# A change to a kernel

A Trainium2 kernel in Tile. Each change is traced through the code before it is run; then its result is given, and at the end why.

## The inputs

From the reference program:

~~~python
D_MODEL = 1024
BATCH = 1
SEQ = 256
DEPTH = 2
HGRN_WIDTH = D_MODEL // 2
HGRN_HEAD_DIM = 128
HGRN_HEADS = HGRN_WIDTH // HGRN_HEAD_DIM
HGRN_CHUNK = 64
HGRN_PROJ = 4 * HGRN_WIDTH
RWKV_WIDTH = D_MODEL // 2
RWKV_HEAD_DIM = 64
RWKV_HEADS = RWKV_WIDTH // RWKV_HEAD_DIM
RWKV_DECAY_LORA = 64
RWKV_AAA_LORA = 64
RWKV_GATE_LORA = 128
RWKV_LN_EPS = 64e-5
RWKV_PROJ = 3 * RWKV_WIDTH + RWKV_DECAY_LORA + RWKV_AAA_LORA + RWKV_GATE_LORA
AR_PROJ = HGRN_PROJ + RWKV_PROJ
ATTN_HEADS = 8
ATTN_HEAD_DIM = D_MODEL // ATTN_HEADS
MOBA_BLOCK = 256
MOBA_TOPK = 3
MOBA_QCHUNK = 64
ROPE_THETA = 10000.0
D_FF = 4 * D_MODEL
PLE_DIM = 256
N_EVEN = (DEPTH + 1) // 2
N_ODD = DEPTH // 2
NORM_EPS = 1e-6
DEPTH_2 = 1
CHUNK = 64
D_MIX = D_MODEL
C_CONV = D_MIX // 4
CONV_WIDTH = 31
N_HEADS = 8
HEAD_DIM = 64
D_ATT = N_HEADS * HEAD_DIM
D_Q_LAT = 256
D_KV_LAT = 128
IDX_HEADS = 8
IDX_DIM = 64
TOPK_MAX = 256
Q_BLOCK = 128
C_POOL = D_MIX // 4
POOL_WINDOWS = (2, 4, 8, 16)
N_GROUPS = 4
def setup_inputs(seed=0):
    out = dict(first_inputs(seed))
    for name, value in second_inputs(seed + 1).items():
        if name != "x":
            out[name + "_2"] = value
    return out
def setup_inputs(seed=0):
    import zlib
    import numpy as np
    out = dict(_drawn_inputs(seed))
    spreads = {}
    factors = {'hgrn_lb': 3.672,
     'hgrn_onorm': 2.802,
     'rwkv_w2': 8.0,
     'rwkv_a2': 3.958,
     'rwkv_kk': 8.0,
     'rwkv_ka': 2.883,
     'rwkv_ln_w': 3.048,
     'rwkv_ln_b': 6.899,
     'q_norm': 8.0,
     'k_norm': 8.0,
     'norm1_g_2': 8.0,
     'conv_b_2': 8.0,
     'conv_ln_g_2': 8.0,
     'conv_ln_b_2': 8.0,
     'q_norm_g_2': 8.0,
     'kv_norm_g_2': 8.0,
     'w_uq_2': 3.973,
     'w_uk_2': 3.839,
     'pool_scale_2': 7.923,
     'norm2_g_2': 6.173,
     'router_g_b_2': 8.0,
     'router_e_b_2': 8.0}
    for name, (base, spread) in spreads.items():
        noise = np.random.default_rng([zlib.crc32(name.encode()), seed]).standard_normal(out[name].shape)
        drawn = base * np.exp(spread * noise) if base else spread * noise
        out[name] = jnp.asarray(drawn.astype(out[name].dtype))
    for name, factor in factors.items():
        out[name] = (out[name] * factor).astype(out[name].dtype)
    return out
~~~

## The kernel

This version passes the check below. Parts that the changes do not touch are left out, as marked.

~~~python
from contextlib import ExitStack
import numpy as np
import concourse.bass as bass
import concourse.tile as tile
from concourse import mybir
from concourse._compat import with_exitstack
F32 = mybir.dt.float32
F32R = mybir.dt.float32r
U8 = mybir.dt.uint8
BF16 = mybir.dt.bfloat16
I32 = mybir.dt.int32
AF = mybir.ActivationFunctionType
ALU = mybir.AluOpType
AX = mybir.AxisListType
PSUM = bass.MemoryType.PSUM
S = 256
D = 1024
KT = 8
# ... lines 19 to 22 left out
def _layout_cols():
    o = 0
    for name, n in (("attn_norm0", 8), ("attn_norm1", 8), ("mlp_norm0", 8), ("mlp_norm1", 8), ("mu", 14),
                    ("w0", 4), ("a0", 4), ("k_k", 4), ("k_a", 4), ("r_k", 4), ("lb", 12), ("norm1_g", 8),
                    ("norm2_g", 8), ("cq_g", 2), ("conv_k", 62), ("conv_b", 2), ("conv_ln_g", 2),
                    ("conv_ln_b", 2), ("pool_scale", 2), ("c", 8)):
        COLS[name] = (o, n)
        o += n
    return o
NCOLS = _layout_cols()
@with_exitstack
def tile_body(ctx, tc, a, out, stop=None, dbg=None):
    nc = tc.nc
    V, A, G, T = nc.vector, nc.scalar, nc.gpsimd, nc.tensor
    mult, add, sub, amax = ALU.mult, ALU.add, ALU.subtract, ALU.max
    const = ctx.enter_context(tc.tile_pool(name="const", bufs=1))
    keep = ctx.enter_context(tc.tile_pool(name="keep", bufs=1))
    wpool = []
# ... lines 41 to 51 stand in the diff
    x = keep.tile([128, 2, D], F32, name="x")
    for tb in range(2):
        nc.sync.dma_start(x[:, tb, :], a["x"][tb * 128:(tb + 1) * 128, :])
    ident = const.tile([128, 128], F32, name="ident")
    nc.scalar.dma_start(ident, a["ident"])
    cols = const.tile([128, NCOLS], F32, name="cols")
    nc.scalar.dma_start(cols, a["cols"])
    ones = const.tile([128, 128], F32, name="ones")
    G.memset(ones, 1.0)
    mhalf = const.tile([128, 16], F32, name="mhalf")
    G.memset(mhalf, -0.5)
    def col(name, i=0, n=1):
        o, _ = COLS[name]
        return cols[:, o + i:o + i + n]
    def row_bcast(pool, name, src, n):
        t = pool.tile([128, n], F32, name=name)
        nc.scalar.dma_start(t, src.partition_broadcast(128))
        return t
    def slab(src, k, n):
        t = wpool[-1].tile([128, k, n], F32, name="w", tag="w", padded_shape=[128, 2048 // n, n])
# ... lines 72 to 79 stand in the diff
    def split_rows(src, k, n):
        t = slab(src, k, n)
        kk = max(1, k // 2)
        res = []
        for k0 in range(0, k, kk):
            hi, lo = split_tile(t[:, k0:k0 + kk, :], kk, n)
            res += [(hi[:, i, :], lo[:, i, :]) for i in range(kk)]
        return res
    def split_cols(src, n):
        t = slab(src, KT, n)
        return [split_tile(t[:, :, c:c + 128], KT, 128) for c in range(0, n, 128)]
    def mm3(p, lhs, rhs, start, stop):
        T.matmul(p, lhs[0], rhs[0], start=start, stop=False)
        T.matmul(p, lhs[1], rhs[0], start=False, stop=False)
        T.matmul(p, lhs[0], rhs[1], start=False, stop=stop)
    def split(dst, i, src, scale=None, bias=None):
        if scale is None:
            A.copy(dst[0], src)
            V.tensor_tensor(dst[1], src, dst[0], sub)
        else:
            A.activation(dst[0], src, AF.Copy, scale=scale)
            V.scalar_tensor_tensor(dst[1], src, scale, dst[0], op0=mult, op1=sub)
    def pair(name):
        return (w0.tile([128, KT, S], F32R, name=name + "h"), w0.tile([128, KT, S], F32R, name=name + "l"))
    def rsqrt_small(outap, inap, scale, eps):
        n = inap.shape[-1]
        G.tensor_scalar(outap, inap, scale, eps, op0=mult, op1=add)
        G.tensor_tensor(outap, outap, mhalf[:, :n], ALU.pow)
    def token_rstd(name):
        ss = w0.tile([128, 2], F32, name="ss", bufs=2)
        rs = keep.tile([128, 2], F32, name=name)
        for tb in range(2):
            junk = w0.tile([128, D], BF16, name="junk")
            A.activation(junk, x[:, tb, :], AF.Square, accum_out=ss[:, tb:tb + 1])
        rsqrt_small(rs, ss, 1.0 / D, EPS)
        return rs, ss
    def transpose_tokens(src, dst, kts, evac):
        for k0 in range(0, len(kts), 2):
            p = psb()
            for i, kt in enumerate(kts[k0:k0 + 2]):
                for tb in range(2):
                    T.transpose(p[:, i * 256 + tb * 128:i * 256 + tb * 128 + 128], src(tb, kt), ident)
            for i, kt in enumerate(kts[k0:k0 + 2]):
                evac(kt, p[:, i * 256:(i + 1) * 256])
    def alt(i):
        return A if i % 2 else V
    def scaled(i, dst, src, s):
        if i % 2:
            A.activation(dst, src, AF.Copy, scale=s)
        else:
            V.tensor_scalar(dst, src, s, None, op0=mult)
    def plain(i, dst, src):
        if i % 2:
            A.copy(dst, src)
        else:
            V.tensor_copy(dst, src)
    def x_to_features(gain):
        xT = pair("xT")
        def ev(kt, p):
            split((xT[0][:, kt, :], xT[1][:, kt, :]), kt, p, None if gain is None else gain[:, kt:kt + 1])
        transpose_tokens(lambda tb, kt: x[:, tb, kt * 128:(kt + 1) * 128], xT, list(range(KT)), ev)
# ... lines 141 to 147 left out
    def dense_tok(act, nkt, src, ncol, consume):
        for n0 in range(0, ncol, 1024):
# ... lines 150 to 152 left out
            for k0 in range(0, nkt, ks):
                w = split_rows(src[k0 * 128:(k0 + ks) * 128, n0:n0 + nn], ks, nn)
# ... lines 155 to 164 left out
            for h in range(nn // 512):
                for tb in range(2):
                    consume(tb, n0 // 512 + h, acc[tb, h])
    def dense_tok1(act, nkt, src, consume):
        acc = [psa(), psa()]
        for k0 in range(0, nkt, 4):
            w = slab(src[k0 * 128:(k0 + 4) * 128, :], 4, 512)
            for i in range(4):
                for tb in range(2):
                    T.matmul(acc[tb], act[:, k0 + i, tb * 128:(tb + 1) * 128], w[:, i, :],
                             start=(k0 + i == 0), stop=(k0 + i == nkt - 1))
        for tb in range(2):
            consume(tb, 0, acc[tb])
    def residual(tb, h, p):
        xs = x[:, tb, h * 512:(h + 1) * 512]
        V.tensor_tensor(xs, xs, p, add)
# ... lines 181 to 186 stand in the diff
            return R.tile(shape, F32, name=name, tag="r4", bufs=17)
        def h4(shape, name):
            return R.tile(shape, F32, name=name, tag="h4", bufs=8)
        cst = R.tile([128, 642], F32, name="c0")
        nc.scalar.dma_start(cst, a["c0"])
        maskE, maskL, scan0, hind = (cst[:, 0:256], cst[:, 256:384], cst[:, 384:640], cst[:, 640:642])
        lvl = R.tile([128, 15 * 128], U8, name="lvl")
        lvf = wpool[-1].tile([128, 15 * 128], F32, name="lvf", tag="w")
        nc.scalar.dma_start(lvf, a["lvl"])
        V.tensor_copy(lvl, lvf)
        ones64 = R.tile([128, 128], F32, name="ones64")
        G.memset(ones64, 0.0)
        for h in range(2):
            G.memset(ones64[h * 64:(h + 1) * 64, h * 64:(h + 1) * 64], 1.0)
        lora = r4([128, 2, 512], "lora")
        nc.scalar.dma_start(lora, a["lora"].rearrange("p (s n) -> p s n", s=2))
        g2w = R.tile([128, 512], F32, name="g2w")
        nc.scalar.dma_start(g2w, a["rwkv_g2"])
        rows = row_bcast(R, "rows0", a["rows0"], 1536)
        onorm, ln_w, ln_b = rows[:, 0:512], rows[:, 512:1024], rows[:, 1024:1536]
        omu = R.tile([128, 14], F32, name="omu")
        V.tensor_scalar(omu, col("mu", 0, 14), -1.0, 1.0, op0=mult, op1=add)
        hw0 = R.tile([128, 8], F32, name="hw0")
        V.tensor_scalar(hw0, col("w0", 0, 8), 0.5, None, op0=mult)
        ka2 = R.tile([128, 8], F32, name="ka2")
        V.tensor_scalar(ka2[:, 0:4], col("k_a", 0, 4), 0.5, None, op0=mult)
        V.tensor_scalar(ka2[:, 4:8], col("k_a", 0, 4), -0.5, 1.0, op0=mult, op1=add)
        rkind = R.tile([128, 4, 2], F32, name="rkind")
# ... lines 215 to 218 left out
        lt = R.tile([128, 4, 8], F32, name="lt")
# ... lines 220 to 225 left out
        rs, _ = token_rstd("rs0")
        xn = [r4([128, D], f"xn{tb}") for tb in range(2)]
        for tb in range(2):
            V.tensor_scalar(xn[tb], x[:, tb, :], rs[:, tb:tb + 1], None, op0=mult)
        hT = w0.tile([128, KT, S], F32, name="hT0", tag="xTh")
        transpose_tokens(lambda tb, kt: xn[tb][:, kt * 128:(kt + 1) * 128], hT, list(range(KT)),
                         lambda kt, p: scaled(kt, hT[:, kt, :], p, col("attn_norm0", kt)))
        def proj(c0, use, ps):
            w = slab(a["w_in_ar"][:, c0:c0 + 256], KT, 256)
            for i in range(2):
                p = ps()[:, 0:256]
                mm_feat(p, w, hT, KT, i * 128)
                use(i, p)
        def shifted(dst, p, t):
            e = RW.tile([128, S + 1], F32, name="ext")
# ... lines 241 to 243 left out
        wa = R.tile([128, S], F32, name="wa")
        gd = R.tile([128, S], F32, name="gd")
# ... lines 246 to 264 left out
        for j2 in range(2):
            sq = RW.tile([128, 2, S], F32, name="sq", tag="t2", bufs=4)
# ... lines 267 to 281 left out
        V.tensor_scalar(ta, ta, 0.5, 0.5, op0=mult, op1=add)
# ... lines 283 to 287 left out
        tot = R.tile([128, 8, 2], F32, name="tot")
# ... lines 289 to 295 left out
        pc = R.tile([128, 4], F32, name="pc")
# ... lines 297 to 302 left out
        for m in range(2):
            for h in range(2):
# ... lines 305 to 309 left out
                bd.append(t)
# ... lines 311 to 313 left out
        rh = r4([128, 4, S], "rh")
        V.tensor_tensor(rh, rx, eL, mult)
        V.tensor_tensor(rx, rx, kp, mult)
        bon = R.tile([128, 2, 8], F32, name="bon")
# ... lines 318 to 324 left out
        for m in range(2):
            f = RW.tile([128, 4, 128], F32, name="bkf", tag="t2", bufs=4)
# ... lines 327 to 338 left out
        for b in range(2):
# ... lines 340 to 351 left out
            for j in range(4):
                js = slice(2 * j, 2 * j + 2)
                for m in range(2):
                    p = psb()
                    for h in range(2):
                        for q, r in enumerate((al, rh)):
# ... lines 358 to 367 left out
        for l in range(1, 7):
            for b in range(2):
                for hh in range(2):
                    hs = slice(4 * hh, 4 * hh + 4)
                    Wm = RW.tile([128, 4, 128], F32, name="Wm", bufs=3)
# ... lines 373 to 405 left out
        Sbd = R.tile([128, 4, 128], F32, name="Sbd")
        G.memset(Sbd[0:64, :, 64:128], 0.0)
        G.memset(Sbd[64:128, :, 0:64], 0.0)
        for b in range(2):
            bs = slice(b * 128, b * 128 + 128)
            X = RW.tile([128, 512], F32, name="X", tag="t2", bufs=4)
            SA = RW.tile([128, 512], F32, name="SA", tag="t2", bufs=4)
# ... lines 413 to 438 left out
            for j in range(4):
                if b:
                    T.matmul(py[:, j * 128:(j + 1) * 128], rh[:, j, bs], Sbd[:, j, :], start=True, stop=False,
# ... lines 442 to 447 left out
            st = RW.tile([128, 8, 4], F32, name="st")
            y = RW.tile([128, 512], F32, name="y", tag="t2", bufs=4)
            y2 = RW.tile([128, 512], F32, name="y2", tag="t2", bufs=4)
# ... lines 451 to 482 left out
        for j2 in range(2):
            def useq(i, p):
                th = RW.tile([128, S], F32, name="th")
                A.activation(th, p, AF.Tanh, scale=0.5)
                V.scalar_tensor_tensor(q[:, 2 * j2 + i, :], th, 1.0, p, op0=add, op1=mult)
# ... lines 488 to 492 left out
        def useg(tb, h, p):
            th = RW.tile([128, 512], F32, name="thg", tag="t2", bufs=4)
            A.activation(th, p, AF.Tanh, scale=0.5)
            V.scalar_tensor_tensor(hg[:, tb, :], th, 1.0, p, op0=add, op1=mult)
            G.tensor_tensor(hg[:, tb, :], hg[:, tb, :], onorm, mult)
        dense_tok1(hT, KT, a["w_in_ar"][:, 1024:1536], usev)
        dense_tok1(hT, KT, a["w_in_ar"][:, 1536:2048], useg)
        ST = h4([128, 2, 4, 128], "ST")
        STx = R.tile([128, 4, 128], F32, name="STx")
# ... lines 502 to 548 left out
        for b in range(2):
# ... lines 550 to 555 left out
            st = RW.tile([128, 4, 2], F32, name="hst")
            o = RW.tile([128, 512], F32, name="ho", tag="t2", bufs=4)
# ... lines 558 to 569 left out
        es.close()
    def ffn(l):
        rs, _ = token_rstd(f"rsf{l}")
        rs2 = keep.tile([128, 2], F32, name=f"rsf2{l}")
        G.tensor_tensor(rs2, rs, rs, mult)
# ... lines 575 to 577 left out
        def up(j):
# ... lines 579 to 582 left out
            mm_feat3(p, wu.pop(j), xT, KT)
            r = work.tile([128, S], F32, name="relu")
            A.activation(r, p, AF.Relu)
            u = work.tile([128, S], F32, name="u")
            uh = work.tile([128, S], F32R, name="uh", bufs=3)
            ul = work.tile([128, S], F32R, name="ul", bufs=3)
# ... lines 589 to 592 left out
        def down(j):
            if j % 2 == 0:
                for i, w in enumerate(split_rows(a["w_down"][l][j * 128:(j + 2) * 128, :], 2, 1024)):
                    wd[j + i] = w
            w, (uh, ul) = wd.pop(j), us.pop(j)
            for tb in range(2):
                ts = slice(tb * 128, tb * 128 + 128)
                for h in range(2):
                    hs = slice(h * 512, h * 512 + 512)
                    mm3(acc[tb][h], (uh[:, ts], ul[:, ts]), (w[0][:, hs], w[1][:, hs]), j == 0, j == 31)
        up(0)
        for j in range(32):
            if j < 31:
                up(j + 1)
            down(j)
        for h in range(2):
# ... lines 609 to 619 stand in the diff
        ss = work.tile([128, 2, 2], F32, name="pss")
        rh = keep.tile([128, 2], F32, name=f"rh{l}")
        for tb in range(2):
            for h in range(2):
                p = psb()
                for k in range(2):
                    T.matmul(p, pT[:, k, tb * 128:(tb + 1) * 128], w[:, k, h * 512:(h + 1) * 512],
                             start=(k == 0), stop=(k == 1))
                junk = work.tile([128, 512], BF16, name="junk2")
                A.activation(junk, p, AF.Square, accum_out=ss[:, tb, h:h + 1])
                V.tensor_tensor(pg[:, tb, h * 512:(h + 1) * 512], p, gr[:, h * 512:(h + 1) * 512], mult)
# ... lines 631 to 636 stand in the diff
            A.activation(th, p, AF.Tanh, scale=0.5)
            V.scalar_tensor_tensor(th, th, 1.0, pg[:, tb, h * 512:(h + 1) * 512], op0=add, op1=mult)
            xs = x[:, tb, h * 512:(h + 1) * 512]
            V.scalar_tensor_tensor(xs, th, rh[:, tb:tb + 1], xs, op0=mult, op1=add)
        dense_tok(xT, KT, a["ple_gate"][l], D, gate)
    def attention(oT):
        es = ctx.enter_context(ExitStack())
        R = es.enter_context(tc.tile_pool(name="R1", bufs=1))
        RW = es.enter_context(tc.tile_pool(name="R1w", bufs=3))
        rot = R.tile([128, 2, 2, 64], F32, name="rot")
        nc.scalar.dma_start(rot, a["rot"].rearrange("p (a b f) -> p a b f", a=2, b=2))
        cm = R.tile([128, 128], F32, name="cm")
        nc.scalar.dma_start(cm, a["causal"])
        gains = row_bcast(R, "gains", a["qkn"], 256)
        tab = R.tile([128, 2, 2, 2, 128], F32, name="tab")
        for m in range(2):
# ... lines 653 to 659 left out
        rs, ss = token_rstd("rs1")
        epsx = R.tile([128, 2], F32, name="epsx")
        G.tensor_scalar(epsx, ss, EPS / D, EPS * EPS, op0=mult, op1=add)
        xT = x_to_features(col("attn_norm1", 0, 8))
        v = R.tile([128, 2, D], F32, name="v")
        qk = {}
        rr = R.tile([128, 2, 2, 8], F32, name="rr")
        def usev(tb, h, p):
            A.activation(v[:, tb, h * 512:(h + 1) * 512], p, AF.Copy, scale=rs[:, tb:tb + 1])
        def useqk(m, half):
            def use(tb, _, p):
                sq = RW.tile([128, 512], F32, name="sq", bufs=2)
# ... lines 672 to 676 left out
                d = qk[m, tb, half] = R.tile([128, 512], F32, name="qk", bufs=6)
# ... lines 678 to 688 left out
        def head(h):
# ... lines 690 to 695 left out
            t = RW.tile([128, 512], F32, name="qkT")
# ... lines 697 to 701 left out
            e = RW.tile([128, 384], F32, name="e")
            st = RW.tile([128, 12], F32, name="ast")
# ... lines 704 to 720 left out
            eT = RW.tile([128, 384], F32, name="eT")
# ... lines 722 to 724 left out
            T.matmul(p[:, 128:256], v[:, 1, hs], eT[:, 256:384], start=False, stop=True, skip_group_check=True)
            split((oT[0][:, h, :], oT[1][:, h, :]), h, p[:, 0:256])
        dense_tok(xT, KT, a["w_qkv"][:, 2048:3072], 1024, usev)
        for half in range(2):
            for m in range(2):
                o = m * 1024 + half * 512
                dense_tok(xT, KT, a["w_qkv"][:, o:o + 512], 512, useqk(m, half))
            for h in range(4):
                head(4 * half + h)
        es.close()
    def modulation(R):
        th = R.tile([128, 8], F32, name="cth")
        cond = R.tile([128, 8, 32], F32, name="cond")
        A.activation(th, col("c", 0, 8), AF.Tanh, scale=0.5)
        V.scalar_tensor_tensor(th, th, 1.0, col("c", 0, 8), op0=add, op1=mult)
        V.tensor_scalar(cond, th[:, :, None].to_broadcast([128, 8, 32]), 0.5, None, op0=mult)
# ... lines 741 to 765 stand in the diff
        return mc.rearrange("p g (s h) i -> p (g s) (h i)", s=2), gates, part
    def second(R, mcf, gates, yT):
# ... lines 768 to 773 stand in the diff
        nc.scalar.dma_start(smallw, a["smallw"])
        w_uq = smallw[:, 0:1024].rearrange("p (k n) -> p k n", k=2)
        w_uk, w_uv = smallw[:, 1024:1536], smallw[:, 1536:2048]
        pool_w = smallw[:, 2048:2304].rearrange("p (i n) -> p i n", i=2)
        c2 = R2.tile([128, 128 + 512], F32, name="c2")
        nc.scalar.dma_start(c2, a["c2"])
# ... lines 780 to 802 stand in the diff
        G.memset(kib[0:64, 1, :], 0.0)
        def use0(i, p):
            if i == 0:
                A.copy(ck, p)
            else:
                V.tensor_copy(kib[0:64, 0, :], p[0:64, :])
                V.tensor_copy(kib[64:128, 1, :], p[64:128, :])
        proj(0, use0)
        qi = R2.tile([128, 4, S], F32, name="qi")
        for j2 in range(2):
            proj(256 + 256 * j2, lambda i, p: plain(i, qi[:, 2 * j2 + i, :], p))
        wf8 = R2.tile([8, S], F32, name="wf8")
        proj(1792, lambda i, p: V.tensor_scalar(wf8, p[0:8, :], 512.0 ** -0.5, None, op0=mult), 1)
        p = psb()
        for tb in range(2):
            T.transpose(p[:, tb * 8:tb * 8 + 8], wf8[:, tb * 128:(tb + 1) * 128], ident[0:8, 0:8])
        wit = R2.tile([128, 2, 8], F32, name="wit")
        V.tensor_copy(wit, p[:, 0:16].rearrange("p (b h) -> p b h", b=2))
        sel = []
        for b in range(2):
            nk = 128 * (b + 1)
            sc = R2.tile([128, nk], F32, name=f"sc{b}")
            for j in range(4):
# ... lines 826 to 828 left out
                rel = RW.tile([128, 2, 256], F32, name="rel")
# ... lines 830 to 837 left out
            for r in range(8):
                m8 = RW.tile([128, 8], F32, name="m8")
# ... lines 840 to 842 left out
            sel.append(sc)
        cg = t2([128, 2, S], "cg")
        csq = t2([128, 2, S], "csq")
# ... lines 846 to 849 left out
        rq = R2.tile([128, 2], F32, name="rq")
        p = psb()
        for tb in range(2):
# ... lines 853 to 857 left out
        qT = R2.tile([128, 4, S], F32, name="qT")
# ... lines 859 to 863 left out
        for tb in range(2):
            T.transpose(p[:, tb * 128:(tb + 1) * 128], ck[:, tb * 128:(tb + 1) * 128], ident)
        ks = R2.tile([128, 4], F32, name="ks")
        for tb in range(2):
            junk = RW.tile([128, 128], BF16, name="kj")
            A.activation(junk, p[:, tb * 128:(tb + 1) * 128], AF.Square, accum_out=ks[:, tb:tb + 1])
        rsqrt_small(ks[:, 2:4], ks[:, 0:2], 1.0 / 128, EPS)
        kn = R2.tile([128, 2, 128], F32, name="kn")
        for tb in range(2):
            V.scalar_tensor_tensor(kn[:, tb, :], p[:, tb * 128:(tb + 1) * 128], ks[:, 2 + tb:3 + tb], kvg, op0=mult, op1=mult)
        p = psb()
        for tb in range(2):
            T.transpose(p[:, tb * 128:(tb + 1) * 128], kn[:, tb, :], ident)
        ckT = R2.tile([128, S], F32, name="ckT")
        A.copy(ckT, p[:, 0:256])
        kbd = []
        for j in range(4):
            t = t2([128, 2, S], f"kbd{j}")
            kbd.append(t)
# ... lines 883 to 888 left out
        vv = R2.tile([128, 2, 512], F32, name="vv")
# ... lines 890 to 893 left out
        for j in range(4):
            e = RW.tile([128, 2, 384], F32, name="de")
            for b in range(2):
# ... lines 897 to 901 left out
                st = RW.tile([128, 8], F32, name="dst")
# ... lines 903 to 912 left out
            for i in range(2):
# ... lines 914 to 916 left out
                eT = RW.tile([128, 384], F32, name="deT")
# ... lines 918 to 924 left out
        u = R2.tile([128, 2, 30 + S], F32, name="u")
        G.memset(u[:, :, 0:30], 0.0)
        av = t2([128, 2, S], "av")
        proj(1024, lambda i, p: A.copy(av[:, i, :], p))
        def useg(i, p):
            th = RW.tile([128, S], F32, name="cgt")
            A.activation(th, p, AF.Tanh, scale=0.5)
            V.scalar_tensor_tensor(u[:, i, 30:], th, 1.0, av[:, i, :], op0=add, op1=mult)
        proj(1280, useg)
        ckh = R2.tile([128, 2, 31], F32, name="ckh")
        V.tensor_scalar(ckh, col("conv_k", 0, 62).rearrange("p (i w) -> p i w", i=2), 0.5, None, op0=mult)
        cv = t2([128, 2, S], "cv")
# ... lines 937 to 942 left out
        hln = R2.tile([128, 4], F32, name="hln")
# ... lines 944 to 946 left out
        for tb in range(2):
            for i in range(2):
                T.transpose(p[:, tb * 256 + i * 128:tb * 256 + (i + 1) * 128], cv[:, i, tb * 128:(tb + 1) * 128], ident)
        ct = t2([128, 2, 256], "ct")
        bs_ = R2.tile([128, 2, 6], F32, name="bns")
        mv = R2.tile([128, 2, 4], F32, name="mv")
        for tb in range(2):
# ... lines 954 to 957 left out
        for tb in range(2):
# ... lines 959 to 963 left out
        for i in range(2):
            yh = RW.tile([128, S], F32, name="yh")
            th = RW.tile([128, S], F32, name="cgt")
            V.tensor_scalar(yh, p[:, i * 256:(i + 1) * 256], hln[:, i:i + 1], hln[:, 2 + i:3 + i], op0=mult, op1=add)
            A.activation(th, yh, AF.Tanh)
            V.scalar_tensor_tensor(yh, th, 1.0, yh, op0=add, op1=mult)
            split((yT[0][:, i, :], yT[1][:, i, :]), i, yh)
        pe = R2.tile([128, 2, 16 + S], F32, name="pe")
        s2 = R2.tile([128, 2, 16 + S], F32, name="s2")
        s4 = R2.tile([128, 2, 16 + S], F32, name="s4")
        G.memset(pe[:, :, 0:16], 0.0)
        proj(1536, lambda i, p: plain(i, pe[:, i, 16:], p))
        G.memset(s2[:, :, 0:16], 0.0)
        G.memset(s4[:, :, 0:16], 0.0)
        G.tensor_tensor(s2[:, :, 1:], pe[:, :, 1:], pe[:, :, 0:15 + S], add)
        G.tensor_tensor(s4[:, :, 2:], s2[:, :, 2:], s2[:, :, 0:14 + S], add)
        G.tensor_tensor(s2[:, 1, 4:], s4[:, 1, 4:], s4[:, 1, 0:12 + S], add)
        G.tensor_copy(s2[64:128, 0, :], s4[64:128, 0, :])
        G.tensor_copy(s4[64:128, 1, :], s2[64:128, 1, :])
        G.tensor_tensor(s2[64:128, 1, 8:], s4[64:128, 1, 8:], s4[64:128, 1, 0:8 + S], add)
        pm = t2([128, 2, S], "pm")
        G.tensor_tensor(pm, s2[:, :, 16:], pinv, mult)
        G.tensor_tensor(pm, pm, pe[:, :, 16:], sub)
        for i in range(2):
            p = psb()
# ... lines 989 to 995 stand in the diff
        return es, mixres
    def moe(R, mcf, gates):
        es = ctx.enter_context(ExitStack())
        R3 = es.enter_context(tc.tile_pool(name="R3", bufs=1))
        RW = es.enter_context(tc.tile_pool(name="R3w", bufs=2))
        gs = R3.tile([128, 8], F32, name="gs3")
        V.scalar_tensor_tensor(gs, mcf[:, 4, :], 1.0, col("norm2_g", 0, 8), op0=add, op1=mult)
        sh = mcf[:, 3, :]
        c3 = R3.tile([128, 36 + 128 + 128 + 32 + 32], F32, name="c3")
        nc.scalar.dma_start(c3, a["c3"])
        iota, tri, base32, gbase = c3[:, 0:128], c3[:, 128:256], c3[:, 256:288], c3[:, 288:320]
        rb = row_bcast(R3, "rb", a["router_b"], 36)
        rw = R3.tile([128, 8, 36], F32, name="rw")
        nc.scalar.dma_start(rw, a["router_w"].rearrange("(k p) n -> p k n", p=128))
        rs, _ = token_rstd("rs3")
        xn = R3.tile([128, 2, D], F32, name="xn3")
        for tb in range(2):
            V.tensor_scalar(xn[:, tb, :], x[:, tb, :], rs[:, tb:tb + 1], None, op0=mult)
        hT = w0.tile([128, KT, S], F32, name="hT3", tag="xTh")
        def affine(i, dst, p, kt):
            if i % 2:
                A.activation(dst, p, AF.Identity, scale=gs[:, kt:kt + 1], bias=sh[:, kt:kt + 1])
            else:
                V.tensor_scalar(dst, p, gs[:, kt:kt + 1], sh[:, kt:kt + 1], op0=mult, op1=add)
        transpose_tokens(lambda tb, kt: xn[:, tb, kt * 128:(kt + 1) * 128], hT, list(range(KT)),
                         lambda kt, p: affine(kt, hT[:, kt, :], p, kt))
        lg = R3.tile([128, 2, 36], F32, name="lg")
        p = psb()
        for tb in range(2):
            for k in range(KT):
                T.matmul(p[:, tb * 36:tb * 36 + 36], hT[:, k, tb * 128:(tb + 1) * 128], rw[:, k, :],
                         start=(k == 0), stop=(k == KT - 1))
        V.tensor_tensor(lg, p[:, 0:72].rearrange("p (b n) -> p b n", b=2), rb[:, None, :].to_broadcast([128, 2, 36]), add)
        dump("lg", lg)
        s1 = R3.tile([128, 2, 8], F32, name="s1")
        t4 = R3.tile([128, 2, 4], F32, name="t4")
        go = R3.tile([128, 2, 4], F32, name="go")
        el = R3.tile([128, 2, 8], F32, name="el")
        t32 = R3.tile([128, 2, 32], F32, name="t32")
        oh = R3.tile([128, 2, 2, 8], F32, name="oh")
        cs = R3.tile([128, 2, 8], F32, name="cs")
        OH = R3.tile([128, 2, 2, 32], F32, name="OH")
        M = R3.tile([128, 2, 32], F32, name="M")
        bc = lambda ap, n: ap.to_broadcast([128, 2, n])
        def first_max(dst, src, mx, n):
            V.tensor_reduce(mx, src, AX.X, amax)
            V.tensor_tensor(dst, src, bc(mx, n), ALU.is_equal)
# ... lines 1043 to 1058 left out
        gt = R3.tile([128, 2, 2], F32, name="gt3")
# ... lines 1060 to 1073 left out
        rk = R3.tile([128, 3, 32], F32, name="rk")
        V.tensor_copy(rk, p[:, 0:96].rearrange("p (b n) -> p b n", b=3))
        over = R3.tile([128, 2, 32], F32, name="over")
        slot = R3.tile([128, 2, 2], F32, name="slot")
        V.tensor_tensor(t32, rk[:, 0:2, :], base32[:, None, :].to_broadcast([128, 2, 32]), add)
        for r in range(1, 8):
            V.tensor_scalar(over, rk[:, 0:2, :], 32.0 * r, 992.0, op0=ALU.is_ge, op1=mult)
            V.tensor_tensor(t32, t32, over, add)
        for k in range(2):
            V.tensor_tensor(over, t32, OH[:, :, k, :], mult)
            V.tensor_reduce(slot[:, :, k:k + 1], over, AX.X, add)
        dump("slot", slot)
        dump("gt", gt)
        cmax = R3.tile([128, 9], F32, name="cmax")
        cint = R3.tile([128, 1], I32, name="cint")
        V.tensor_reduce(cmax[:, 0:1], rk[:, 2, :], AX.X, amax)
        for r in range(1, 8):
            V.tensor_scalar(cmax[:, r:r + 1], cmax[:, 0:1], 32.0 * r, None, op0=ALU.is_gt)
        V.tensor_reduce(cmax[:, 8:9], cmax[:, 1:8], AX.X, add)
        V.tensor_copy(cint, cmax[:, 8:9])
        more = R3.tile([128, 4], F32, name="more")
        V.tensor_scalar(more, slot.rearrange("p b k -> p (b k)"), -1024.0, None, op0=add)
# ... lines 1096 to 1101 stand in the diff
            o2 = RW.tile([128, 2, 128], F32, name="o2")
            for tb in range(2):
                c0, c1 = sl[:, 2 * tb:2 * tb + 1], sl[:, 2 * tb + 1:2 * tb + 2]
                V.tensor_scalar(oo[:, tb, :], iota, c0, None, op0=ALU.is_equal)
                V.scalar_tensor_tensor(oo[:, tb, :], iota, c1, oo[:, tb, :], op0=ALU.is_equal, op1=add)
                V.tensor_scalar(og[:, tb, :], iota, c0, gt[:, tb, 0:1], op0=ALU.is_equal, op1=mult)
                V.tensor_scalar(o2[:, tb, :], iota, c1, gt[:, tb, 1:2], op0=ALU.is_equal, op1=mult)
                V.tensor_tensor(og[:, tb, :], og[:, tb, :], o2[:, tb, :], add)
            xg = RW.tile([128, 8, 128], F32, name="xg")
            for k0 in range(0, 8, 4):
                p = psb()
                for i in range(4):
                    for tb in range(2):
                        T.matmul(p[:, i * 128:(i + 1) * 128], xn[:, tb, (k0 + i) * 128:(k0 + i + 1) * 128], oo[:, tb, :],
                                 start=(tb == 0), stop=(tb == 1))
                for i in range(4):
                    affine(i, xg[:, k0 + i, :], p[:, i * 128:(i + 1) * 128], k0 + i)
            hp = []
# ... lines 1120 to 1127 stand in the diff
                hp.append(p)
            th = RW.tile([128, 512], F32, name="mth")
            A.activation(th, hp[0], AF.Tanh, scale=0.5)
            V.scalar_tensor_tensor(th, th, 1.0, hp[0], op0=add, op1=mult)
            V.scalar_tensor_tensor(th, th, 0.5, hp[1], op0=mult, op1=mult)
            p = psb()
            for i in range(4):
                T.transpose(p[:, i * 128:(i + 1) * 128], th[:, i * 128:(i + 1) * 128], ident)
            ht = RW.tile([128, 4, 128], F32, name="ht")
            A.copy(ht, p.rearrange("p (i s) -> p i s", i=4))
            p = psb()
            for tb in range(2):
                T.transpose(p[:, tb * 128:(tb + 1) * 128], og[:, tb, :], ident)
            ogT = RW.tile([128, 256], F32, name="ogT")
            A.copy(ogT, p[:, 0:256])
# ... lines 1143 to 1150 stand in the diff
                y = RW.tile([128, 512], F32, name="y3")
                A.copy(y, p)
                for tb in range(2):
                    T.matmul(acc[tb][h], ogT[:, tb * 128:(tb + 1) * 128], y, start=first, stop=last)
# ... lines 1155 to 1166 stand in the diff
        rounds = nc.values_load(cint[0:1, 0:1], min_val=0, max_val=7)
        with tc.If(rounds > 0):
            with tc.For_i(0, rounds, 1):
                with tc.For_i(0, 32, 4) as e0:
                    acc = [[psa() for h in range(2)] for tb in range(2)]
                    es4 = bass.ds(e0, 4)
                    group(more, a["exp_w1"][es4], a["exp_w3"][es4], a["exp_w2"][es4], acc, True, True)
# ... lines 1174 to 1225 stand in the diff
    def fcol(v):
        return np.ascontiguousarray(v.reshape(-1, 128).T)
    mu = g["rwkv_mu"][0]
    parts = {
        "attn_norm0": fcol(g["attn_norm"][0]), "attn_norm1": fcol(g["attn_norm"][1]),
        "mlp_norm0": fcol(g["mlp_norm"][0]), "mlp_norm1": fcol(g["mlp_norm"][1]),
        "mu": fcol(np.concatenate([mu[1536:1792], mu[512:1024], mu[0:512], mu[1024:1536]])),
        "w0": fcol(g["rwkv_w0"][0]), "a0": fcol(g["rwkv_a0"][0]), "k_k": fcol(g["rwkv_kk"][0]),
        "k_a": fcol(g["rwkv_ka"][0]), "r_k": fcol(g["rwkv_rk"][0]),
        "lb": np.ascontiguousarray(g["hgrn_lb"].reshape(3, 4, 128).transpose(2, 1, 0)).reshape(128, 12),
        "norm1_g": fcol(g["norm1_g_2"][0]), "norm2_g": fcol(g["norm2_g_2"][0]), "cq_g": fcol(g["q_norm_g_2"][0]),
        "conv_k": np.ascontiguousarray(g["conv_k_2"][0].reshape(31, 2, 128).transpose(2, 1, 0)).reshape(128, 62),
        "conv_b": fcol(g["conv_b_2"][0]), "conv_ln_g": fcol(g["conv_ln_g_2"][0]),
        "conv_ln_b": fcol(g["conv_ln_b_2"][0]), "pool_scale": fcol(g["pool_scale_2"][0]), "c": fcol(g["c_2"][0]),
    }
    d = {"x": g["x"][0], "cols": np.concatenate([parts[n] for n in COLS], 1)}
# ... lines 1242 to 1259 left out
    d["ple_proj"], d["ple_norm"], d["ple_gate"] = g["ple_proj"], g["ple_norm"], g["ple_gate"]
# ... lines 1261 to 1271 left out
    d["w_z"] = np.concatenate([w[:, 768:896], ki, ki, w[:, 896:1408], w[:, 512:768], w[:, 0:512], w[:, 1480:1736],
                               w[:, 1472:1480], np.zeros((D, 120), f)], 1)
# ... lines 1274 to 1286 left out
    d["router_w"] = np.concatenate([g["router_g_w_2"][0], g["router_e_w_2"][0].reshape(D, 32)], 1)
# ... lines 1288 to 1292 left out
    d["final_g"] = g["final_g_2"]
    return d
def kernel(**inputs):
# ... lines 1296 to 1301 left out
    for name, v in host(inputs).items():
        v = np.ascontiguousarray(v)
        arrays[f"in_{name}_dram"] = v
        args[name] = nc.dram_tensor(f"in_{name}_dram", v.shape, _mybir.dt.from_np(v.dtype), kind="ExternalInput").ap()
    out = nc.dram_tensor("out_0_dram", (S, D), F32, kind="ExternalOutput").ap()
# ... lines 1307 to 1309 left out
    return r.results[0]["out_0_dram"].reshape(1, S, D)
~~~

## The check

Each version is built for the chip and then run in the instruction-level simulator with its race detector on. The run must end, and the outputs must be finite and agree with the reference within bounds. A version can fail by a data race, a semaphore race, a deadlock, NaN or inf, wrong values, a read of memory that it has not written, or a refusal by the build. The simulator fills memory that was never written with NaN and refuses most reads of bytes that still belong to an earlier tile. Tile gives a tile its slot at its first write; tiles of one tag take their slots in the order in which the code first writes them, while other ready work may be reordered; a deadlock over slots is found when the kernel is built.

## Change 1, to the kernel above

~~~diff
--- before.py
+++ after.py
@@ -41,11 +41,13 @@
     wsp = []
     w0 = ctx.enter_context(tc.tile_pool(name="w0", bufs=1))
     pa = ctx.enter_context(tc.tile_pool(name="pa", bufs=4, space=PSUM))
-    pb = ctx.enter_context(tc.tile_pool(name="pb", bufs=4, space=PSUM))
+    ppool = []
     def psa():
         return pa.tile([128, 512], F32, name="acc")
     def psb():
-        return pb.tile([128, 512], F32, name="pb")
+        return ppool[0].tile([128, 512], F32, name="pb")
+    def psf():
+        return ppool[1].tile([128, 512], F32, name="pf")
     def dump(name, ap):
         if dbg is not None and name in dbg:
             nc.sync.dma_start(dbg[name], ap)
@@ -72,8 +74,8 @@
         nc.sync.dma_start(t, src.rearrange("(k p) n -> p k n", p=128))
         return t
     def split_tile(src, k, n):
-        hi = wsp[-1].tile([128, k, n], F32R, name="whi", padded_shape=[128, 1024 // n, n])
-        lo = wsp[-1].tile([128, k, n], F32R, name="wlo", padded_shape=[128, 1024 // n, n])
+        t = wsp[-1].tile([128, 2, k, n], F32R, name="s", tag="s", padded_shape=[128, 2, 1024 // n, n])
+        hi, lo = t[:, 0], t[:, 1]
         A.copy(hi, src)
         V.tensor_tensor(lo, src, hi, sub)
         return hi, lo
@@ -181,6 +183,7 @@
     def mixer0(aT):
         es = ctx.enter_context(ExitStack())
         wpool.append(es.enter_context(tc.tile_pool(name="wp0", bufs=3)))
+        ppool.append(es.enter_context(tc.tile_pool(name="pb0", bufs=4, space=PSUM)))
         R = es.enter_context(tc.tile_pool(name="R0", bufs=1))
         RW = es.enter_context(tc.tile_pool(name="R0w", bufs=2))
         def r4(shape, name):
@@ -609,11 +612,10 @@
             for tb in range(2):
                 xs = x[:, tb, h * 512:(h + 1) * 512]
                 V.scalar_tensor_tensor(xs, acc[tb][h], rs2[:, tb:tb + 1], xs, op0=mult, op1=add)
-    def ple(l):
+    def ple_rows(l):
         pT = work.tile([128, 2, S], F32, name="pT")
         nc.scalar.dma_start(pT, a["pT"][l].rearrange("(k p) t -> p k t", p=128))
-        w = wf.tile([128, 2, D], F32, name="wf", tag="wf")
-        nc.sync.dma_start(w, a["ple_proj"][l].rearrange("(k p) n -> p k n", p=128))
+        w = slab(a["ple_proj"][l], 2, D)
         gr = work.tile([128, D], F32, name="rowb", bufs=1)
         nc.scalar.dma_start(gr, a["ple_norm"][l].partition_broadcast(128))
         pg = work.tile([128, 2, D], F32, name="pg", bufs=1)
@@ -631,6 +633,9 @@
         G.tensor_tensor(rh, ss[:, :, 0], ss[:, :, 1], add)
         rsqrt_small(rh, rh, 1.0 / D, EPS)
         G.tensor_scalar(rh, rh, 0.5, None, op0=mult)
+        return pg, rh
+    def ple(l, rows):
+        pg, rh = rows
         xT = x_to_features(None)
         def gate(tb, h, p):
             th = work.tile([128, 512], F32, name="th")
@@ -741,25 +746,25 @@
         mc = R.tile([128, 3, 4, 4], F32, name="mc")
         gates = [R.tile([128, D], F32, name=f"gate{n}") for n in range(2)]
         def part(g):
-            mb = R.tile([128, 512], F32, name="mb")
+            mb = R.tile([128, 512], F32, name="mb", bufs=2)
             for q in range(4):
                 nc.scalar.dma_start(mb[32 * q:32 * q + 32], a["mod_b"][g * 2048 + q * 512:g * 2048 + q * 512 + 512].partition_broadcast(32))
-            p = psb()
+            p = psf()
             for k in range(KT):
-                w = wf.tile([128, 2048], F32, name="wf", tag="wf")
+                w = wm.tile([128, 2048], F32, name="wm", tag="w")
                 nc.sync.dma_start(w, a["mod_w"][k * 128:(k + 1) * 128, g * 2048:(g + 1) * 2048])
                 for q in range(4):
                     T.matmul(p[32 * q:32 * q + 32, :], cond[:, k, :], w[:, q * 512:(q + 1) * 512],
                              start=(k == 0), stop=(k == KT - 1))
             V.tensor_tensor(mb, p, mb, add)
-            p = psb()
+            p = psf()
             for i in range(4):
                 T.transpose(p[:, i * 128:(i + 1) * 128], mb[:, i * 128:(i + 1) * 128], ident)
             V.tensor_copy(mc[:, g], p.rearrange("p (i q r) -> p q i r", i=4, q=4)[:, :, :, 0])
             for n, (gg, q0) in enumerate(((1, 0), (2, 2))):
                 for i in range(2):
                     if gg == g:
-                        p = psb()
+                        p = psf()
                         T.matmul(p, ident[:, 32 * (q0 + i):32 * (q0 + i) + 1].to_broadcast([128, 128]), mb,
                                  start=True, stop=True)
                         A.copy(gates[n][:, i * 512:(i + 1) * 512], p)
@@ -768,6 +773,8 @@
         es = ctx.enter_context(ExitStack())
         R2 = es.enter_context(tc.tile_pool(name="R2", bufs=1))
         RW = es.enter_context(tc.tile_pool(name="R2w", bufs=2))
+        def t2(shape, name):
+            return R2.tile(shape, F32, name=name, tag="t2", bufs=9)
         gs = R2.tile([128, 8], F32, name="gs")
         V.scalar_tensor_tensor(gs, mcf[:, 1, :], 1.0, col("norm1_g", 0, 8), op0=add, op1=mult)
         smallw = R2.tile([128, 2304], F32, name="smallw")
@@ -780,23 +787,23 @@
         dmask, pinv = c2[:, 0:128], c2[:, 128:640].rearrange("p (i t) -> p i t", i=2)
         kvg = row_bcast(R2, "kvg", a["kv_g"], 128)
         rs, _ = token_rstd("rs2")
-        xn = [wf.tile([128, D], F32, name="xnw", tag="wf") for tb in range(2)]
-        for tb in range(2):
-            V.tensor_scalar(xn[tb], x[:, tb, :], rs[:, tb:tb + 1], None, op0=mult)
+        xn = {}
+        for h in range(2):
+            for tb in range(2):
+                t = xn[tb, h] = t2([128, 2, S], "xn").rearrange("p a b -> p (a b)")
+                V.tensor_scalar(t, x[:, tb, h * 512:(h + 1) * 512], rs[:, tb:tb + 1], None, op0=mult)
         hT = pair("xT")
         def ev(kt, p):
             t = RW.tile([128, S], F32, name="hf")
             V.tensor_scalar(t, p, gs[:, kt:kt + 1], mcf[:, 0, kt:kt + 1], op0=mult, op1=add)
             split((hT[0][:, kt, :], hT[1][:, kt, :]), kt, t)
-        transpose_tokens(lambda tb, kt: xn[tb][:, kt * 128:(kt + 1) * 128], None, list(range(KT)), ev)
+        transpose_tokens(lambda tb, kt: xn[tb, kt // 4][:, kt % 4 * 128:(kt % 4 + 1) * 128], None, list(range(KT)), ev)
         def proj(c0, use, n=2):
             w = split_cols(a["w_z"][:, c0:c0 + 128 * n], 128 * n)
             for i in range(n):
                 p = psb()[:, 0:256]
                 mm_feat3(p, w[i], hT, KT)
                 use(i, p)
-        def t2(shape, name):
-            return R2.tile(shape, F32, name=name, tag="t2", bufs=9)
         ck = R2.tile([128, S], F32, name="ck")
         kib = t2([128, 2, S], "kib")
         G.memset(kib[64:128, 0, :], 0.0)
@@ -989,7 +996,7 @@
             T.matmul(p[:, 0:256], pool_w[:, i, :], pm[:, i, :], start=True, stop=True)
             split((yT[0][:, 6 + i, :], yT[1][:, 6 + i, :]), i, p[:, 0:256], col("pool_scale", i))
         def mixres(tb, h, p):
-            t = work.tile([128, 512], F32, name="th")
+            t = t2([128, 2, S], "mix").rearrange("p a b -> p (a b)")
             hs = slice(h * 512, h * 512 + 512)
             V.tensor_tensor(t, p, gates[0][:, hs], mult)
             V.tensor_tensor(x[:, tb, hs], x[:, tb, hs], t, add)
@@ -1096,6 +1103,15 @@
         sg = R3.tile([128, 8, 4], F32, name="sg")
         V.tensor_tensor(sg, slot.rearrange("p b k -> p (b k)")[:, None, :].to_broadcast([128, 8, 4]),
                         gbase.rearrange("p (g c) -> p g c", g=8), sub)
+        slots = ([(wm, "w")] * 2 + [(we, "w")] * 4 + [(wpool[-1], "w")] * 3 + [(wsp[-1], "s")] * 4
+                 + [(w0, "aTh"), (w0, "aTl"), (w0, "xTl")])
+        turn = [0]
+        def expert(src):
+            pool, tag = slots[turn[0] % len(slots)]
+            turn[0] += 1
+            t = pool.tile([128, 4, 512], F32, name="ew", tag=tag)
+            nc.sync.dma_start(t, src.rearrange("e p n -> p e n"))
+            return t
         def group(sl, w1, w3, w2, acc, first, last):
             oo = RW.tile([128, 2, 128], F32, name="oo")
             og = RW.tile([128, 2, 128], F32, name="og")
@@ -1120,8 +1136,7 @@
             for w in (w1, w3):
                 p = psb()
                 for k in range(KT):
-                    t = wpool[-1].tile([128, 4, 512], F32, name="w", tag="w")
-                    nc.sync.dma_start(t, w[:, k * 128:(k + 1) * 128, :].rearrange("e p n -> p e n"))
+                    t = expert(w[:, k * 128:(k + 1) * 128, :])
                     for e in range(4):
                         T.matmul(p[32 * e:32 * e + 32, :], xg[:, k, 32 * e:32 * e + 32], t[:, e, :],
                                  start=(k == 0), stop=(k == KT - 1))
@@ -1143,8 +1158,7 @@
             for h in range(2):
                 p = psb()
                 for i in range(4):
-                    t = wpool[-1].tile([128, 4, 512], F32, name="w", tag="w")
-                    nc.sync.dma_start(t, w2[:, i * 128:(i + 1) * 128, h * 512:(h + 1) * 512].rearrange("e p n -> p e n"))
+                    t = expert(w2[:, i * 128:(i + 1) * 128, h * 512:(h + 1) * 512])
                     for e in range(4):
                         T.matmul(p[32 * e:32 * e + 32, :], ht[:, i, 32 * e:32 * e + 32], t[:, e, :],
                                  start=(i == 0), stop=(i == 3))
@@ -1155,12 +1169,15 @@
         def add_moe(acc):
             for h in range(2):
                 for tb in range(2):
-                    t = work.tile([128, 512], F32, name="th")
+                    t = RW.tile([128, 512], F32, name="mth")
                     hs = slice(h * 512, h * 512 + 512)
                     V.tensor_tensor(t, acc[tb][h], gates[1][:, hs], mult)
                     V.tensor_tensor(x[:, tb, hs], x[:, tb, hs], t, add)
         acc = [[psa() for h in range(2)] for tb in range(2)]
         for g in range(8):
+            if g == 7:
+                fg = wm.tile([128, D], F32, name="fg", tag="w", padded_shape=[128, 2048])
+                nc.scalar.dma_start(fg, a["final_g"].partition_broadcast(128))
             es4 = slice(4 * g, 4 * g + 4)
             group(sg[:, g, :], a["exp_w1"][es4], a["exp_w3"][es4], a["exp_w2"][es4], acc, g == 0, g == 7)
         add_moe(acc)
@@ -1174,52 +1191,48 @@
                     add_moe(acc)
                     V.tensor_scalar(more, more, -128.0, None, op0=add)
         es.close()
-    def finish():
-        fg = work.tile([128, D], F32, name="rowb", bufs=1)
-        nc.scalar.dma_start(fg, a["final_g"].partition_broadcast(128))
         rs, _ = token_rstd("rs4")
         for tb in range(2):
-            o = work.tile([128, D], F32, name="o")
+            o = wsp[-1].tile([128, D], F32, name="o", tag="s")
             V.scalar_tensor_tensor(o, x[:, tb, :], rs[:, tb:tb + 1], fg, op0=mult, op1=mult)
             nc.sync.dma_start(out[tb * 128:(tb + 1) * 128, :], o)
     aT = pair("aT")
     mixer0(aT)
+    ppool[:] = [ctx.enter_context(tc.tile_pool(name="pb", bufs=3, space=PSUM)),
+                ctx.enter_context(tc.tile_pool(name="pf", bufs=1, space=PSUM))]
     RM = ctx.enter_context(tc.tile_pool(name="RM", bufs=1, reuse_waits="tile"))
-    ew = ctx.enter_context(ExitStack())
-    wpool.append(ew.enter_context(tc.tile_pool(name="wp", bufs=3, reuse_waits="tile")))
-    wsp.append(ew.enter_context(tc.tile_pool(name="ws", bufs=4, reuse_waits="tile")))
-    wf = ew.enter_context(tc.tile_pool(name="wf", bufs=2, reuse_waits="tile"))
+    wm = ctx.enter_context(tc.tile_pool(name="wm", bufs=2, reuse_waits="tile"))
+    wpool.append(ctx.enter_context(tc.tile_pool(name="wp", bufs=3, reuse_waits="tile")))
+    wsp.append(ctx.enter_context(tc.tile_pool(name="ws", bufs=4, reuse_waits="tile")))
     e1 = ctx.enter_context(ExitStack())
     work = e1.enter_context(tc.tile_pool(name="work1", bufs=2, reuse_waits="tile"))
     dense_tok(aT, KT, a["w_out_ar"], D, residual)
     dump("x1", x)
+    rows = ple_rows(0)
     ffn(0)
     dump("x2", x)
-    ple(0)
+    ple(0, rows)
     dump("x3", x)
+    mcf, gates, part = modulation(RM)
     oT = pair("aT")
     attention(oT)
     dense_tok(oT, KT, a["w_o"], D, residual)
     dump("x4", x)
-    mcf, gates, part = modulation(RM)
+    part(0)
+    rows = ple_rows(1)
     ffn(1)
-    ple(1)
+    ple(1, rows)
     dump("x5", x)
+    part(1)
+    part(2)
     e1.close()
-    part(0)
     yT = pair("aT")
     es, mixres = second(RM, mcf, gates, yT)
-    part(1)
-    part(2)
-    work = es.enter_context(tc.tile_pool(name="work2", bufs=2, reuse_waits="tile"))
     dense_tok(yT, KT, a["w_out2"], D, mixres)
     es.close()
-    ew.close()
     dump("x6", x)
-    work = ctx.enter_context(tc.tile_pool(name="work3", bufs=2, reuse_waits="tile"))
-    wpool.append(ctx.enter_context(tc.tile_pool(name="we", bufs=10, reuse_waits="tile")))
+    we = ctx.enter_context(tc.tile_pool(name="we", bufs=4, reuse_waits="tile"))
     moe(RM, mcf, gates)
-    finish()
 def host(inputs):
     f = np.float32
     g = {k: np.asarray(v) for k, v in inputs.items()}
~~~

### Trace

1. Hunks in order.
 - PSUM: pool `pb` (4 banks) becomes `ppool`; `psb` uses `ppool[0]`, `psf` uses `ppool[1]`.
 - `split_tile`: one tile `[128, 2, k, n]`, tag "s", replaces `whi`/`wlo`.
 - `mixer0`: opens `pb0`, 4 banks.
 - `ple` splits into `ple_rows` and `ple`; the projection uses `slab`.
 - `part`: `mb` gets bufs=2, PSUM comes from `psf`, weights from `wm`.
 - `second`: `t2` is defined earlier; `xn` becomes four t2 tiles.
 - `mixres`: its temporary is a t2 tile.
 - `moe`: `expert` rotates over a `slots` list; `add_moe` uses tag "mth"; `fg` is loaded at g == 7.
 - Tail: `finish` is folded into `moe`, `o` comes from tag "s", and pools and calls are reordered.

2. PSUM banks. `pa` holds 4. `pb0` holds 4 inside `mixer0`, whose `es.close()` comes before `pb` (3) and `pf` (1) open. The sum is 8 banks both times, the bank count the Trainium skill gives. `ppool[0]` exists before the first `psb`, because `mixer0` appends it in its opening lines; `ppool[:] =` later replaces the list contents. No `psf` call comes before that, since `part(0)` runs after attention.

3. Does any printed place hold four `psb` tiles? In `group`, `hp[0]` and `hp[1]` are held while `th` is computed, then `p = psb()` takes the third bank. The two holds end with vector operations that do not read that third tile. The `xg` tiles are each drained by `affine`, and the `w2` tiles by `A.copy(y, p)`. In `second`, each printed `p` is drained before the next but one. Parts of the attention and sparse-attention loops are left out, so their count cannot be formed there; the printed pieces show one tile after another.

4. `psf` with one bank. In `part`, the first `p` collects 8 × 4 matmuls and `V.tensor_tensor(mb, p, mb, add)` reads it. The second `p` takes transposes of `mb`, then `V.tensor_copy(mc[:, g], ...)` drains it. For g = 1 the next two are each drained by `A.copy(gates[0]...)`. Each predecessor's last reader is independent of the successor, so one bank suffices. Quadrant writes `p[32 * q:32 * q + 32]` with `start=(k == 0)` clear bits by bank and quadrant, so the four groups do not clear each other.

5. `split_tile` shapes. For `split_rows` with k=2, n=1024: kk=1, so the tile is [128,2,1,1024], padded to 2 × 1024 × 4 = 8192 bytes. With k=4, n=512: kk=2, the same bytes. For `split_cols`: [128,2,8,128], the same again. `t[:, 0]` is [128,k,n], matching `src`, and `hi[:, i, :]` still indexes it. Four slots hold four pairs, as four `whi` plus four `wlo` did. In ffn, up to two down pairs are live beside the up pairs, so the need is unchanged.

6. `ple_rows`. `slab(a["ple_proj"][l], 2, D)` gives [128,2,1024], with the same DMA rearrangement. Does anything in it read `x`? It reads `pT`, `ple_proj` and `ple_norm` and not `x`, so moving it before `ffn` changes no value. `pg` (bufs=1) lives through `ffn`; its next writer is `ple_rows(1)`, after `ple(0, rows)`, whose last `gate` read frees it. `rh` has its own name per l. `gate` takes `pg, rh` from `rows`, so both names are bound.

7. Modulation order. `cond` is written in `modulation(RM)` before `part(0)`. `second` reads `mcf[:, 1, :]` and `mcf[:, 0, ...]`, from g = 0. `mixres` reads `gates[0]`, written at g = 1; `add_moe` reads `gates[1]`, written at g = 2. All three parts run before `second`, so every byte has a writer first.

8. `xn` in t2. h=0 covers columns 0–511, and kt 0..3 read `xn[tb, 0]` at 0,128,256,384; kt=5 reads `xn[tb, 1]` at 128, feature 640; kt=7 reads at 384, feature 896. The indices agree. Four of nine slots are live, then `kib` takes a fifth; all four die with the transposes. The `mix` tiles start when only `pm` is near its end, and R2 stays open until after `dense_tok(yT, ...)`. Its shape [128,512] matches `p`.

9. `expert` slots: 2+4+3+4+3 = 16, each 8192 bytes. Are `aTh`, `aTl`, `xTl` free? `aTh`/`aTl` last held `yT`, whose last read is the `w_out2` projection. `xTl` last held the low part of `hT` in `second`. `hT3` takes only `xTh`, which is absent from the list, so no live tile blocks the ring.

10. Does `fg` starve tag "w" of `wm`? A group makes 16 + 8 = 24 calls. Groups 0–6 make 168, so group 7 starts at turn 168, index 8. Its `wm` turns are 176 and 177. `fg` is first written before them and stays live to the end, leaving one slot. Turn 176 takes it, and 177 follows after its four matmuls; slots come from a free pool, so `fg`'s slot is not demanded. The runtime loop body starts at turn 192, index 0, and meets `wm` at 192, 193, 208, 209, again one after another. `fg` itself waits for turn 160 or 161, of group 6, whose readers need nothing from group 7. The suspected cycle does not form.

11. End of the kernel. `es.close()` closes R3, but `fg` is in `wm`, `o` in `wsp[-1]`, and `rs4` in `keep`, all open. `o` is 4096 bytes in an 8192-byte slot. `add_moe`'s "mth" tile lives in `RW`, used only before that close. No printed line uses `work` after `e1.close()`.

12. Space during attention, in bytes per partition. const 1792, w0 34880, keep 8544, RM 13536 (with `mb` at 4096), wm+wp+ws 16384+24576+32768 = 73728, work1 32832, R1 27296, R1w 19648. The sum is 212256 against about 212,800, so about 550 bytes remain; the growth is 2048 from `mb`. The skill gives the limit as about 208 KiB, so this is tight but inside.

13. Space in `moe`: 1792+34880+8544+13536+73728, plus `we` 32768, R3 about 13600 and R3w 28672, is about 207500, inside. In `second`, `mb` adds 2048 while the dropped `work2` frees 4096, a net fall.

14. Weighing. No step led to a fault. The riskiest new access is `fg` pinned in a two-slot tag that the expert ring and the runtime loop also use; it closes because each `wm` expert tile ends with its own four matmuls and the other slot is free. The remaining doubts are the about 550 bytes of step 12 and the bank count in left-out lines. The forecast is a pass.

Verdict before the run: it passes the check (chance of passing: 79 in 100).

### Result

The version deadlocked.

~~~text
DeadlockException: Deadlock detected!
Tile ew_10053 (needed by I-9983, BassTileConditionalBlock from kernel.py::1185) is waiting for a slot of tag 'w' of pool 'wm' (bufs=2); only 1 of that tag's slots is held (by fg_9743), but this control-flow block can't start until as many are free as its body uses.
If the tiles on a line above must be live at the same time, raise bufs= for their tag or give some of them another tag.
  line 1320, in kernel: with _tile.TileContext(nc) as tc:
~~~

## Trying a fix

The message says that the conditional block of kernel.py line 1185, which needs ew_10053, cannot start until both slots of tag 'w' in pool 'wm' are free, while fg_9743 holds one. The change's `fg = wm.tile(...)` at g == 7 set this off: its last reader follows `with tc.If(rounds > 0)`. The body's `group` makes 24 `expert` calls over 16 slots, so it uses both `wm` slots. Step 10 assumed that one free slot sufficed. The block waits for `fg`, and `fg` for a read after the block. `fg` needs a slot that the body never takes. Tag "aTh" of `w0`, whose last tile `yT` held, supplies 8192 bytes once it leaves `slots`, without new space, and keeps the early load. No other printed tile shows this slip.

~~~diff
--- before.py
+++ after.py
@@ -1105,5 +1105,5 @@
                         gbase.rearrange("p (g c) -> p g c", g=8), sub)
         slots = ([(wm, "w")] * 2 + [(we, "w")] * 4 + [(wpool[-1], "w")] * 3 + [(wsp[-1], "s")] * 4
-                 + [(w0, "aTh"), (w0, "aTl"), (w0, "xTl")])
+                 + [(w0, "aTl"), (w0, "xTl")])
         turn = [0]
         def expert(src):
@@ -1177,5 +1177,5 @@
         for g in range(8):
             if g == 7:
-                fg = wm.tile([128, D], F32, name="fg", tag="w", padded_shape=[128, 2048])
+                fg = w0.tile([128, D], F32, name="fg", tag="aTh")
                 nc.scalar.dma_start(fg, a["final_g"].partition_broadcast(128))
             es4 = slice(4 * g, 4 * g + 4)
~~~

Both `wm` slots are free at the block once the straight-line experts are read, and the body never asks for "aTh". `fg` fits its 4096 bytes into the existing 8192-byte slot, so no pool grows. The ring falls to 15 slots; turn 192 now starts at index 12, and each expert tile still ends with its own four matmuls. The remaining risk is a later fault that the deadlock hid, such as a race in the loop or wrong values. Chance of passing: 85 in 100.

The patched version passed the check.

The run confirms that the deadlock is gone once `fg` holds no slot that the block's body takes; the patched version was not run on a chip. The patch cures the fault and keeps the load at `g == 7`. It gives up one ring slot, 15 in place of 16. The two hunks were not tested apart. Loading `fg` after the block could also serve, at the price of the early load.

## Why change 1 failed

A Tile `If` block is scheduled as one discrete unit, and the slots for the tiles first written in its body must be free before it starts; the exact demand comes from the message. The read of `fg` cannot move ahead of the block, because it also needs the `x` that `add_moe` updates inside.

Before change 1, `finish` loaded `fg` after the block, into tag "rowb" of `work`, and the experts used pool "we".

On a chip. The build stops while the instructions are being ordered, so no program exists and nothing reaches a chip.

The trace in hindsight. Step 10 went wrong, and step 14 repeated it. Step 10 reasoned for turns 176 and 177 that "slots come from a free pool, so `fg`'s slot is not demanded"; it placed the loop body's tiles at turns 192, 193, 208 and 209 correctly, then carried that reasoning over to them with "again one after another". That fits the unrolled groups 0 to 7; it was assumed for a control-flow block without checking.

The printed code showed what to ask: `with tc.If(rounds > 0):` encloses `group(more, ...)`, and `slots` names both slots of `wm`. Step 10 noted that `fg` "stays live to the end" but never asked how the block as a whole gets its slots.

The turn numbers of step 10 and the 212256-byte sum of step 12 recount correctly. In the patched version the ring is shorter, so those turns fall on other slots.

To carry over. When a tile that is written before a Tile `If` block and read after it is put into a tag that the block's body also uses, subtract its slot from `bufs` and check that what remains covers every slot the body uses. Here the body's tiles could have followed one another in one slot, and that did not lower the need below two.
